# Modulation weight load: two more staging buffers and the bias row folded into the partial sums

A Trainium2 kernel in raw Bass, reviewed for correctness before it was run.

## The reference

~~~python
import jax, jax.numpy as jnp
from jax import lax
import numpy as np
D_MODEL = 1024
BATCH = 1
SEQ = 512
DEPTH = 1
GLA_HEADS = 4
GLA_DK = 64
GLA_DV = 128
GLA_LOWRANK = 16
GLA_GATE_NORM = 16.0
GLA_CHUNK = 64
SWA_HEADS = 8
SWA_KV_HEADS = 2
SWA_HD = 64
WINDOW = 128
ROPE_THETA = 500000.0
ROPE_DIMS = SWA_HD // 4
N_GROUPS = 4
EXPERTS_PER_GROUP = 8
TOP_K_IN_GROUP = 2
D_EXPERT = 256
EPS = 1e-6
GLA_WIDTH = GLA_HEADS * GLA_DV
SWA_WIDTH = SWA_HEADS * SWA_HD
MIX_WIDTH = GLA_WIDTH + SWA_WIDTH
IN_SIZES = (GLA_HEADS * GLA_DK,
            GLA_HEADS * GLA_DK,
            GLA_WIDTH,
            GLA_WIDTH,
            GLA_LOWRANK,
            SWA_WIDTH,
            SWA_KV_HEADS * SWA_HD,
            SWA_KV_HEADS * SWA_HD)
IN_WIDTH = sum(IN_SIZES)
kernel_name = "hymba_gla_swa_sink_hier_moe_adaln"
def rmsnorm(x, g):
    x32 = x.astype(jnp.float32)
    y = x32 * lax.rsqrt(jnp.mean(x32 * x32, axis=-1, keepdims=True) + EPS)
    return y.astype(x.dtype) * g
def rope_tables(positions):
    inv_freq = ROPE_THETA ** (-jnp.arange(0, ROPE_DIMS, 2, dtype=jnp.float32) / ROPE_DIMS)
    ang = positions.astype(jnp.float32)[..., None] * inv_freq
    return jnp.cos(ang)[:, :, None, :], jnp.sin(ang)[:, :, None, :]
def partial_rope(x, cos, sin):
    half = ROPE_DIMS // 2
    x32 = x.astype(jnp.float32)
    x1, x2, rest = x32[..., :half], x32[..., half:ROPE_DIMS], x32[..., ROPE_DIMS:]
    out = jnp.concatenate([x1 * cos - x2 * sin, x2 * cos + x1 * sin, rest], axis=-1)
    return out.astype(x.dtype)
def gla_mixer(q, k, v, g_out, a_low, w_a2, b_a2, gn_gain):
    B, S = q.shape[:2]
    nc, C, H, dk, dv = S // GLA_CHUNK, GLA_CHUNK, GLA_HEADS, GLA_DK, GLA_DV
    f32 = jnp.float32
    log_a = jax.nn.log_sigmoid((a_low @ w_a2 + b_a2).astype(f32)) / GLA_GATE_NORM
    log_a = log_a.reshape(B, nc, C, H, dk)
    qc = q.astype(f32).reshape(B, nc, C, H, dk) * (dk ** -0.5)
    kc = k.astype(f32).reshape(B, nc, C, H, dk)
    vc = v.astype(f32).reshape(B, nc, C, H, dv)
    b = jnp.cumsum(log_a, axis=2)
    b_last = b[:, :, -1:]
    q_dec = qc * jnp.exp(b)
    k_dec = kc * jnp.exp(-b)
    causal = jnp.tril(jnp.ones((C, C), dtype=bool))
    scores = jnp.einsum('bnthd,bnshd->bnhts', q_dec, k_dec)
    scores = jnp.where(causal, scores, 0.0)
    o_intra = jnp.einsum('bnhts,bnshe->bnthe', scores, vc)
    kv = jnp.einsum('bnshd,bnshe->bnhde', kc * jnp.exp(b_last - b), vc)
    decay = jnp.exp(b_last[:, :, 0])
    def step(state, inp):
        kv_n, dec_n = inp
        return dec_n[..., None] * state + kv_n, state
    s0 = jnp.zeros((B, H, dk, dv), f32)
    _, s_prev = lax.scan(step, s0, (jnp.moveaxis(kv, 1, 0), jnp.moveaxis(decay, 1, 0)))
    s_prev = jnp.moveaxis(s_prev, 0, 1)
    o_inter = jnp.einsum('bnthd,bnhde->bnthe', q_dec, s_prev)
    o = (o_intra + o_inter).reshape(B, S, H, dv)
    o = rmsnorm(o, gn_gain)
    o = o * jax.nn.silu(g_out.astype(f32).reshape(B, S, H, dv))
    return o.reshape(B, S, H * dv).astype(q.dtype)
def swa_sink_mixer(q, k, v, sinks, cos, sin):
    B, S = q.shape[:2]
    W, hd, Hkv = WINDOW, SWA_HD, SWA_KV_HEADS
    G = SWA_HEADS // Hkv
    nb = S // W
    q = partial_rope(q.reshape(B, S, SWA_HEADS, hd), cos, sin)
    k = partial_rope(k.reshape(B, S, Hkv, hd), cos, sin)
    qb = q.reshape(B, nb, W, Hkv, G, hd) * (hd ** -0.5)
    kb = k.reshape(B, nb, W, Hkv, hd)
    vb = v.reshape(B, nb, W, Hkv, hd)
    pad = ((0, 0), (1, 0), (0, 0), (0, 0), (0, 0))
    kk = jnp.concatenate([jnp.pad(kb, pad)[:, :-1], kb], axis=2)
    vv = jnp.concatenate([jnp.pad(vb, pad)[:, :-1], vb], axis=2)
    scores = jnp.einsum('bnqkgd,bnskd->bnkgqs', qb, kk).astype(jnp.float32)
    q_pos = jnp.arange(W)[:, None] + W
    k_pos = jnp.arange(2 * W)[None, :]
    rel = q_pos - k_pos
    band = (rel >= 0) & (rel < W)
    blk = jnp.arange(nb)[:, None, None]
    valid = band[None] & ((blk > 0) | (k_pos[None] >= W))
    scores = jnp.where(valid[None, :, None, None], scores, -jnp.inf)
    sink = jnp.broadcast_to(sinks.astype(jnp.float32).reshape(Hkv, G)[None, None, :, :, None, None],
                            scores.shape[:-1] + (1,))
    probs = jax.nn.softmax(jnp.concatenate([scores, sink], axis=-1), axis=-1)[..., :-1]
    out = jnp.einsum('bnkgqs,bnskd->bnqkgd', probs.astype(vv.dtype), vv)
    return out.reshape(B, S, SWA_HEADS * hd)
def hier_moe(h, w_grp, b_grp, w_exp, b_exp, w_gate, w_up, w_down):
    T = h.shape[0]
    grp_logits = (h @ w_grp + b_grp).astype(jnp.float32)
    grp_prob = jax.nn.softmax(grp_logits, axis=-1)
    grp_idx = jnp.argmax(grp_logits, axis=-1)
    grp_gate = jnp.take_along_axis(grp_prob, grp_idx[:, None], axis=1)[:, 0]
    exp_logits = (h @ w_exp + b_exp).astype(jnp.float32).reshape(T, N_GROUPS, EXPERTS_PER_GROUP)
    sel_logits = jnp.take_along_axis(exp_logits, grp_idx[:, None, None], axis=1)[:, 0]
    top_vals, top_idx = lax.top_k(sel_logits, TOP_K_IN_GROUP)
    top_w = jax.nn.softmax(top_vals, axis=-1) * grp_gate[:, None]
    within = jnp.sum(jax.nn.one_hot(top_idx, EXPERTS_PER_GROUP, dtype=jnp.float32) * top_w[..., None], axis=1)
    combine = (jax.nn.one_hot(grp_idx, N_GROUPS, dtype=jnp.float32)[:, :, None] * within[:, None, :]).astype(h.dtype)
    out = jnp.zeros_like(h)
    for gi in range(N_GROUPS):
        a = jnp.einsum('td,edf->tef', h, w_gate[gi])
        u = jnp.einsum('td,edf->tef', h, w_up[gi])
        act = jax.nn.silu(a) * u * combine[:, gi, :, None]
        out = out + jnp.einsum('tef,efd->td', act, w_down[gi])
    return out
def setup_inputs(seed: int = 0) -> dict:
    key = jax.random.key(seed)
    ks = jax.random.split(key, 24)
    D, L = D_MODEL, DEPTH
    nrm = lambda k, shape, s: jax.random.normal(k, shape, jnp.float32) * s
    return {
        "x": nrm(ks[0], (BATCH, SEQ, D), 1.0),
        "c": nrm(ks[1], (BATCH, D), 1.0),
        "positions": (jnp.arange(SEQ, dtype=jnp.int32)[None, :]
                      + jax.random.randint(ks[2], (BATCH, 1), 0, 1024, dtype=jnp.int32)),
        "ada_w": nrm(ks[3], (L, D, 6 * D), D ** -0.5),
        "ada_b": nrm(ks[4], (L, 6 * D), 0.02),
        "norm_mix_g": 1.0 + nrm(ks[5], (L, D), 0.02),
        "w_in": nrm(ks[6], (L, D, IN_WIDTH), D ** -0.5),
        "gla_w_a2": nrm(ks[7], (L, GLA_LOWRANK, GLA_HEADS * GLA_DK), GLA_LOWRANK ** -0.5),
        "gla_b_a2": nrm(ks[8], (L, GLA_HEADS * GLA_DK), 0.02),
        "gla_norm_g": 1.0 + nrm(ks[9], (L, GLA_HEADS, GLA_DV), 0.02),
        "swa_sinks": nrm(ks[10], (L, SWA_HEADS), 0.5),
        "w_out": nrm(ks[11], (L, MIX_WIDTH, D), MIX_WIDTH ** -0.5),
        "norm_ffn_g": 1.0 + nrm(ks[12], (L, D), 0.02),
        "w_grp": nrm(ks[13], (L, D, N_GROUPS), D ** -0.5),
        "b_grp": nrm(ks[14], (L, N_GROUPS), 0.01),
        "w_exp": nrm(ks[15], (L, D, N_GROUPS * EXPERTS_PER_GROUP), D ** -0.5),
        "b_exp": nrm(ks[16], (L, N_GROUPS * EXPERTS_PER_GROUP), 0.01),
        "w_gate": nrm(ks[17], (L, N_GROUPS, EXPERTS_PER_GROUP, D, D_EXPERT), D ** -0.5),
        "w_up": nrm(ks[18], (L, N_GROUPS, EXPERTS_PER_GROUP, D, D_EXPERT), D ** -0.5),
        "w_down": nrm(ks[19], (L, N_GROUPS, EXPERTS_PER_GROUP, D_EXPERT, D), D_EXPERT ** -0.5),
        "final_norm_g": 1.0 + nrm(ks[20], (D,), 0.02),
    }
def reference(x, c, positions, ada_w, ada_b, norm_mix_g, w_in, gla_w_a2, gla_b_a2, gla_norm_g,
              swa_sinks, w_out, norm_ffn_g, w_grp, b_grp, w_exp, b_exp, w_gate, w_up, w_down,
              final_norm_g):
    B, S, D = x.shape
    cos, sin = rope_tables(positions)
    c_act = jax.nn.silu(c)
    split_pts = [int(p) for p in np.cumsum(IN_SIZES)[:-1]]
    for l in range(DEPTH):
        mod = (c_act @ ada_w[l] + ada_b[l])[:, None, :]
        sh_a, sc_a, gt_a, sh_f, sc_f, gt_f = jnp.split(mod, 6, axis=-1)
        h = rmsnorm(x, norm_mix_g[l]) * (1.0 + sc_a) + sh_a
        proj = h @ w_in[l]
        g_q, g_k, g_v, g_g, g_a, s_q, s_k, s_v = jnp.split(proj, split_pts, axis=-1)
        o_gla = gla_mixer(g_q, g_k, g_v, g_g, g_a, gla_w_a2[l], gla_b_a2[l], gla_norm_g[l])
        o_swa = swa_sink_mixer(s_q, s_k, s_v, swa_sinks[l], cos, sin)
        mix = jnp.concatenate([o_gla, o_swa], axis=-1) @ w_out[l]
        x = x + gt_a * mix
        h = rmsnorm(x, norm_ffn_g[l]) * (1.0 + sc_f) + sh_f
        y = hier_moe(h.reshape(B * S, D), w_grp[l], b_grp[l], w_exp[l], b_exp[l],
                     w_gate[l], w_up[l], w_down[l]).reshape(B, S, D)
        x = x + gt_f * y
    return rmsnorm(x, final_norm_g)
_drawn_inputs = setup_inputs
def setup_inputs(seed=0):
    import zlib
    import numpy as np
    out = dict(_drawn_inputs(seed))
    spreads = {}
    factors = {'gla_b_a2': 5.789,
     'gla_norm_g': 7.24,
     'swa_sinks': 17.935,
     'b_grp': 20.055,
     'b_exp': 20.404,
     'final_norm_g': 9.08,
     'norm_ffn_g': 4.301}
    for name, (base, spread) in spreads.items():
        noise = np.random.default_rng([zlib.crc32(name.encode()), seed]).standard_normal(out[name].shape)
        drawn = base * np.exp(spread * noise) if base else spread * noise
        out[name] = __import__('jax').numpy.asarray(drawn.astype(out[name].dtype))
    for name, factor in factors.items():
        out[name] = (out[name] * factor).astype(out[name].dtype)
    return out
~~~

## The kernel before

This version passed the check below.

Parts that the change does not touch are left out, as marked.

~~~python
from contextlib import ExitStack
import numpy as np
import concourse.bass as bass
from concourse import mybir
P = 128
SEQ, D = 512, 1024
NB = SEQ // P
KD = D // P
GH, DK, DV, RANK = 4, 64, 128, 16
CHUNK = 64
SH, SKV, HD = 8, 2, 64
ROPE = HD // 4
HALF = ROPE // 2
THETA = 500000.0
NG, EPG = 4, 8
NE = NG * EPG
F = 256
FC = F // P
EPS = 1e-6
CQ, CK, CV, CG = 0, GH * DK, 2 * GH * DK, 2 * GH * DK + GH * DV
CA = CG + GH * DV
CSQ = CA + RANK
CSK = CSQ + SH * HD
CSV = CSK + SKV * HD
WIN = CSV + SKV * HD
CHUNKS = [(CA, CA + 512), (CA + 512, WIN), (CQ, CV), (CV, CG), (CG, CA)]
NCH = len(CHUNKS)
PARTS = [1, 0, 2, 4, 3, 5]
PC = 512
NPC = 2 * len(PARTS)
KH = KD // 2
TILE = 64
DEEP = SEQ // TILE - 1
ROWS = SEQ
XT = 2 * SEQ // TILE - 1
PAD = 8192
BIG = 1.0e30
SLOTS = 5
OUTS = 4
NT = NE + 1
NP = (NT + 1) // 2
F32, I32, U32 = mybir.dt.float32, mybir.dt.int32, mybir.dt.uint32
ALU = mybir.AluOpType
ACT = mybir.ActivationFunctionType
AX = mybir.AxisListType.X
def _projected(n, first, second, mods=()):
    last = n + 1 == NB
    return ([first, ("gla_decay", n), ("probs_turn", n), second, *mods, ("gla_operands", n)] +
            ([] if last else [("attn_turn", n + 1)]) + [("attn_value", n), ("gla_scores", n)] +
            ([("gate_scale", 0), ("mix_turn", 0)] if last else [("attn_score", n + 1)]) + [("gla_output", n)] +
            ([] if last else [("attn_exp", n + 1)]))
MIXER_ORDER = (
# ... lines 53 to 65 left out
     ("out_proj", 2, 0, 4), ("count", 0), ("places", 0), ("x_turn", 1), ("out_proj", 2, 0, 8), ("rows", 1), ("ids", 0),
     ("mix_turn", 3), ("out_proj", 2, 1, 4), ("router", 1), ("out_proj", 2, 1, 8), ("norm2", 2),
     ("out_proj", 3, 0, 4), ("count", 1), ("places", 1), ("x_turn", 2), ("out_proj", 3, 0, 8), ("rows", 2), ("ids", 1),
     ("router", 2), ("out_proj", 3, 1, 8), ("norm2", 3), ("count", 2), ("x_turn", 3), ("places", 2), ("rows", 3),
     ("router", 3), ("ids", 2), ("count", 3), ("places", 3), ("ids", 3)]
)
FIRST = [0, 2, 1, 3] + list(range(4, NPC))
X_BANK = [4, 5, 6, 3, 4, 5, 6, 4]
SMALL = 16 * 9
CONSTS = 44
TURN = {s: n for n, s in enumerate(s for s in MIXER_ORDER if s[0] in ("proj", "mod"))}
def layer_kernel(nc, x, c, positions, ada_w, ada_b, norm_mix_g, w_in, gla_w_a2, gla_b_a2, gla_norm_g,
                 swa_sinks, w_out, norm_ffn_g, w_grp, b_grp, w_exp, b_exp, w_gate, w_up, w_down,
                 final_norm_g, out):
    h_rows = nc.dram_tensor("h_rows", [SEQ, D], F32, kind="Internal").ap()
    y_rows = nc.dram_tensor("y_rows", [2 * SEQ, D], F32, kind="Internal").ap()
    table = nc.dram_tensor("pair_table", [ROWS * NE, 1], I32, kind="Internal").ap()
    with ExitStack() as ctx:
        def sb(name, shape, dt=F32):
            return ctx.enter_context(nc.sbuf_tensor(name, shape, dt))
        def sem(name):
            return ctx.enter_context(nc.semaphore(name))
        CW = [hi - lo for lo, hi in CHUNKS]
        ring = sb("ring", [P, KD * WIN])
        at_c = {}
        off = 0
        for ch in (3, 4, 2, 0, 1):
            at_c[ch] = off
            off += KD * CW[ch]
        win_sb = [ring[:, at_c[ch]:at_c[ch] + KD * CW[ch]].rearrange("p (k n) -> p k n", k=KD)
                  for ch in range(NCH)]
        wide = sb("wide", [P, KD * D])
        ada_sb = [wide[:, i * KH * PC:(i + 1) * KH * PC].rearrange("p (k n) -> p k n", k=KH) for i in range(3)]
        o_ = 3 * KH * PC
        acc = wide[:, o_:o_ + 2 * PC].rearrange("p (a n) -> p a n", a=2)
        acc2 = wide[:, o_ + 2 * PC:o_ + 3 * PC]
        brow = wide[0:1, o_ + 3 * PC:o_ + 4 * PC]
        wout_sb = wide[:, :].rearrange("p (k n) -> p k n", k=KD)
        xres = sb("xres", [P, NB, D])
        hreg = sb("hreg", [P, KD * SEQ])
        hT = hreg[:, :].rearrange("p (k t) -> p k t", k=KD)
        proj = sb("proj", [P, NB, WIN])
        pflat = proj[:, :, :].rearrange("p b n -> p (b n)")
        scm = proj[:, :, 0:D]
        def shared(ch, start, size):
            return ring[:, at_c[ch] + start:at_c[ch] + start + size]
        probs = shared(0, 0, SH * 2 * P).rearrange("p (h s) -> p h s", h=SH)
        probsT = shared(0, SH * 2 * P, SH * 2 * P).rearrange("p (h c q) -> p h c q", h=SH, c=2)
        ropet = shared(0, 0, 4 * NB * 10 * HALF).rearrange("p (f b h d) -> p f b h d", f=4, b=NB, h=10)
        loga = shared(1, 0, NB * GH * DK).rearrange("p (b n) -> p b n", b=NB)
        lexp = shared(1, NB * GH * DK, NB * GH * DK).rearrange("p (b n) -> p b n", b=NB)
        gqT = shared(1, 1024, 512).rearrange("p (h t) -> p h t", h=GH)
        gqTm = shared(1, 1536, 512).rearrange("p (h t) -> p h t", h=GH)
        ebr = shared(2, 0, 512)
        enb = shared(2, 512, 256)
        krem = shared(2, 768, 256)
        qdup = shared(2, 1024, 512).rearrange("p (h c d) -> p h c d", h=GH, c=2)
        krm = shared(2, 1536, 512).rearrange("p (h c d) -> p h c d", h=GH, c=2)
        gkT = shared(2, 2048, 256).rearrange("p (h t) -> p h t", h=2)
        aT = shared(2, 2304, 512).rearrange("p (h t) -> p h t", h=GH)
        state = shared(2, 2816, 512).rearrange("p (h v) -> p h v", h=GH)
        kdec = shared(2, 3328, 256)
        osq = shared(2, 3584, 512)
        early = sb("early", [P, 2 * D])
        gt_a, mo_t = early[:, 0:D], early[:, D:2 * D]
        spare = sb("spare", [P, D])
        gt_f = sb("gt_f", [P, D])
        gla_g = sb("gla_g", [P, GH * DV])
        turned = sb("turned", [P, 4 * P + SKV * NB * P])
        sqT = turned[:, 0:4 * P].rearrange("p (h t) -> p h t", h=4)
        skT = turned[:, 4 * P:].rearrange("p (v b t) -> p v b t", v=SKV, b=NB)
        lowT = spare[0:32, 0:SEQ]
        wa2 = sb("wa2", [RANK + 1, GH * DK])
        fin_g = spare
        gt_fh = gt_f[:, 0:D // 2]
        ident = sb("ident", [P, P])
        causal = sb("causal", [P, P])
        u16 = sb("u16", [P, P])
        r16 = sb("r16", [P, P])
        ind16 = sb("ind16", [P, 2])
        blockm = sb("blockm", [P, P])
        band = sb("band", [P, 2 * P])
        ones = sb("ones", [P, P])
        ccol = sb("ccol", [P, KD])
        csil = sb("csil", [P, KD])
        mcol = sb("mcol", [P, 4, KD])
        ssq = sb("ssq", [P, 16])
        rstd = sb("rstd", [P, 16])
        halfm = sb("halfm", [P, 4])
        posi = sb("posi", [P, NB], I32)
        freq = sb("freq", [P, HALF])
        ang = sb("ang", [P, 3, NB * HALF])
        trig = sb("trig", [P, 2, NB * HALF])
        sinks = sb("sinks", [P, SH])
        sm = sb("sm", [P, 6, SH])
        dec = sb("dec", [P, 8])
        ps = [ctx.enter_context(nc.psum_tensor(f"ps{i}", [P, 512], F32)) for i in range(8)]
        consts, chain, c_in, x_in0 = (
            sem(n) for n in ('consts', 'chain', 'c_in', 'x_in0'))
        x_in1, x_in2, x_in3, pos_in = (
            sem(n) for n in ('x_in1', 'x_in2', 'x_in3', 'pos_in'))
        gain_in, small_in, ada_in0, ada_in1 = (
            sem(n) for n in ('gain_in', 'small_in', 'ada_in0', 'ada_in1'))
        ada_in2, brow_in, win_in0, win_in1 = (
            sem(n) for n in ('ada_in2', 'brow_in', 'win_in0', 'win_in1'))
        win_in2, win_in3, win_in4, wout_in = (
            sem(n) for n in ('win_in2', 'win_in3', 'win_in4', 'wout_in'))
        silu_e, ssq_ready, mean1_ready, rstd1_ready = (
            sem(n) for n in ('silu_e', 'ssq_ready', 'mean1_ready', 'rstd1_ready'))
        xs_ready, ada_rows, bias_added, acc_ready = (
            sem(n) for n in ('xs_ready', 'ada_rows', 'bias_added', 'acc_ready'))
        mod_col, col_vec, x_turned, h_dve = (
            sem(n) for n in ('mod_col', 'col_vec', 'x_turned', 'h_dve'))
        h_act = sem('h_act')
        turn_ready, turn_free, ang_ready, trig_ready = (
            sem(n) for n in ('turn_ready', 'turn_free', 'ang_ready', 'trig_ready'))
        rope_done, low_turned, low_ready, logit_ready = (
            sem(n) for n in ('rope_done', 'low_turned', 'low_ready', 'logit_ready'))
        logit_copied, negabs_ready, negabs_exp, ln_ready = (
            sem(n) for n in ('logit_copied', 'negabs_ready', 'negabs_exp', 'ln_ready'))
        loga_ready = sem('loga_ready')
        attn_turned, attn_copied, scores_ready, scores_masked = (
            sem(n) for n in ('attn_turned', 'attn_copied', 'scores_ready', 'scores_masked'))
        rowmax_ready, probs_ready, probs_scaled, probs_turned = (
            sem(n) for n in ('rowmax_ready', 'probs_ready', 'probs_scaled', 'probs_turned'))
        probs_copied, values_ready, attn_out = (
            sem(n) for n in ('probs_copied', 'values_ready', 'attn_out'))
        gla_logs, gla_exps, gla_ops, gla_turned = (
            sem(n) for n in ('gla_logs', 'gla_exps', 'gla_ops', 'gla_turned'))
        gla_q_copied, gla_k_copied, gla_scored, gla_masked = (
            sem(n) for n in ('gla_q_copied', 'gla_k_copied', 'gla_scored', 'gla_masked'))
        gla_kv, gla_state, gla_out, gla_squared = (
            sem(n) for n in ('gla_kv', 'gla_state', 'gla_out', 'gla_squared'))
        gla_mean, gla_rstd, gla_normed, gate_ready = (
            sem(n) for n in ('gla_mean', 'gla_rstd', 'gla_normed', 'gate_ready'))
        gate_scaled = sem('gate_scaled')
        mix_turned, mix_copied, out_proj_done, x1_done = (
            sem(n) for n in ('mix_turned', 'mix_copied', 'out_proj_done', 'x1_done'))
        squares2, mean2, rstd2, xn_ready = (
            sem(n) for n in ('squares2', 'mean2', 'rstd2', 'xn_ready'))
        h_st0, h_st1, h_st2, h_st3 = (
            sem(n) for n in ('h_st0', 'h_st1', 'h_st2', 'h_st3'))
        x1_turned, x1_copied, bias_ready, bias_out = (
            sem(n) for n in ('x1_turned', 'x1_copied', 'bias_ready', 'bias_out'))
        ids_ops, ids_summed, bias_summed = (
            sem(n) for n in ('ids_ops', 'ids_summed', 'bias_summed'))
        logits_ready, logits_read, pairs_marked, places_ready = (
# ... lines 213 to 242 left out
        w_out_v = w_out.rearrange("l (k p) n -> p (l k) n", p=P)
        ada_v = ada_w.rearrange("l (p k) n -> p (l k) n", k=KD)
        x_v = x.rearrange("a (b p) d -> (a b) p d", p=P)
        out_v = out.rearrange("a (b p) d -> (a b) p d", p=P)
# ... lines 247 to 249 left out
        PART = KD * F
        part = [[ring[:, (3 * i + a) * PART:(3 * i + a + 1) * PART] for a in range(3)] for i in range(3)]
        part += [[wide[:, a * PART:(a + 1) * PART] for a in range(3)]]
        part += [[hreg[:, 0:PART], early[:, :], wide[:, 3 * PART:4 * PART]]]
        wg_sb = [t[0].rearrange("p (k f) -> p k f", k=KD) for t in part]
        wu_sb = [t[1].rearrange("p (k f) -> p k f", k=KD) for t in part]
# ... lines 256 to 269 left out
        NR = NG + NE
# ... lines 271 to 287 left out
        depths = rt[:, 940:940 + DEEP]
        extra_i = rt[:, 948:949].bitcast(I32)
        xtile_i = rt[:, 950:950 + 2 * XT].bitcast(I32).rearrange("p (a n) -> p a n", a=2)
        scat_ids = rt[:, 672:672 + NE].bitcast(I32)
        gath_ids = rt[:, 704:704 + NP].bitcast(I32)
        xids = rt[:, 724:728].bitcast(I32)
        xrun = rt[:, 736:736 + 4 * NE].rearrange("p (a n) -> p a n", a=4)
        xcol = rt[:, 864:864 + 4 * XT].rearrange("p (a n) -> p a n", a=4)
        EOFF = [0]
        def take(n):
            EOFF[0] += n
            return pflat[:, EOFF[0] - n:EOFF[0]]
        hg = [take(D) for i in range(2)]
        heT = [take(KD * P).rearrange("p (k t) -> p k t", k=KD) for i in range(2)]
        eo = [take(D // 2) for i in range(OUTS)]
        sg = [take(F)[TILE:P, :] for i in range(2)]
        eact = [take(F)[0:TILE, :] for i in range(2)]
        eactT = [take(FC * TILE).rearrange("p (c t) -> p c t", c=FC) for i in range(2)]
        xmask = take(XT * NE).rearrange("p (t n) -> p t n", t=XT)
        xdeep = take(DEEP * NE).rearrange("p (n m) -> p n m", n=NE)
        assert EOFF[0] <= NB * WIN
        padt = shared(1, 2048, ROWS * NE // P // 2).bitcast(I32)
        y_sb = [[ring[:, (2 * b + r) * D:(2 * b + r + 1) * D] for r in range(2)] for b in range(NB)]
        x_in = [x_in0, x_in1, x_in2, x_in3]
        y_in = [[y_in0, y_in1, y_in2, y_in3], x_in]
        block = ctx.enter_context(nc.Block())
        def bc(ap, shape):
            return ap.broadcast_to(shape)
        def score_place(h):
            return 3 + h % 2 + 2 * (h // 4), (h // 2 % 2) * 256
        def bank_of(stage):
            return stage[2] if stage[0:2] == ("proj", 0) else TURN[stage] % 2
        def logit_bank(b):
            return 3 if b else 7
        def place_bank(b):
            return 2 if b % 2 == 0 else 7
        def trig_b(i):
            return trig[:, i, :].rearrange("p (b d) -> p b d", b=NB).unsqueeze(2).broadcast_to([P, NB, 10, HALF])
        @block.sync
        def _(sp):
            sp.dma_start(ccol[:, :], c.rearrange("a (p k) -> (a p) k", k=KD)).then_inc(c_in, 16)
            ada_sem = [ada_in0, ada_in1, ada_in2]
            def piece(i):
                col = PARTS[i // 2] * D + (i % 2) * PC
                n = FIRST.index(i)
                for kh in range(2):
                    q = 2 * n + kh
                    if q >= 3:
                        sp.wait_ge(ada_rows, KH * (q - 2))
                    sp.dma_start(ada_sb[q % 3], ada_v[:, kh * KH:(kh + 1) * KH, col:col + PC])\
                        .then_inc(ada_sem[q % 3], 16)
                if n >= 1:
                    sp.wait_ge(bias_added, n)
                sp.dma_start(brow, ada_b[0:1, col:col + PC]).then_inc(brow_in, 16)
            def win(ch):
                lo, hi = CHUNKS[ch]
                sp.dma_start(win_sb[ch], w_in_v[:, :, lo:hi])\
                    .then_inc([win_in0, win_in1, win_in2, win_in3, win_in4][ch], 16)
            piece(0)
            for b in range(NB):
                sp.dma_start(xres[:, b, :], x_v[b]).then_inc(x_in[b], 16)
            piece(2)
            win(0)
            piece(1)
            piece(3)
            win(1)
            for i in range(4, 8):
                piece(i)
            win(2)
            piece(8)
            piece(9)
            win(3)
            piece(10)
            win(4)
            piece(11)
            sp.wait_ge(turn_ready, TURN[("mod", NPC - 1)] + 1)
            sp.dma_start(wout_sb[:, 0:4, :], w_out_v[:, 0:4, :]).then_inc(wout_in, 16)
            for kv in range(SKV):
                sp.dma_start(wout_sb[kv * HD:(kv + 1) * HD, 4:8, :],
                             w_out[0, GH * DV + kv * 4 * HD:GH * DV + (kv + 1) * 4 * HD, :]
                             .rearrange("(j d) n -> d j n", d=HD)).then_inc(wout_in, 16)
            def gates(e, u):
                sp.dma_start(part[u][0], gate_v[e]).then_inc(w_sem[u], 16)
                sp.dma_start(part[u][1], up_v[e]).then_inc(w_sem[u], 16)
            def downs(e, u):
                sp.dma_start(wd_sb[u], down_v[e]).then_inc(wd_sem[u], 16)
            def places_of(e, at, n):
                with nc.allow_non_contiguous_dma("one id a place"):
                    for a in range(2):
                        sp.dma_start(xids[a * TILE:(a + 1) * TILE, 0:1],
# ... lines 378 to 407 left out
                sp.wait_ge(e_down, n - SLOTS + 1)
                downs(n if n < NE else first, n % SLOTS)
            extra = sp.value_load(extra_i[0:1, 0:1], min_val=0, max_val=XT)
            with sp.If(extra > 1):
                sp.wait_ge(e_down, NT)
                sp.wait_ge(xidx_ready, 3)
                sp.sem_inc(ov_free, 1)
                with sp.Fori(1, extra) as m:
                    e = sp.value_load(xtile_i[0:1, 0, bass.ds(m, 1)], min_val=0, max_val=NE - 1)
                    at = sp.value_load(xtile_i[0:1, 1, bass.ds(m, 1)], min_val=0, max_val=DEEP * TILE * NE)
                    sp.wait_ge(ov_free, m + 0)
                    gates(e, NT % SLOTS)
                    downs(e, NT % SLOTS)
                    places_of(e, at, m)
                sp.wait_ge(ov_free, extra + 0)
                sp.sem_inc(ov_done, 1)
            for i in range(OUTS):
                sp.wait_ge(scat[i], 16 * len(range(i, NT, OUTS)))
            for b in range(NB):
                for r in range(2):
                    sp.dma_start(y_sb[b][r], y_rows[r * SEQ + b * P:r * SEQ + (b + 1) * P, :])\
                        .then_inc(y_in[r][b], 16)
            for b in range(NB):
                for i in range(2):
                    cols = slice(512 * i, 512 * (i + 1))
                    sp.wait_ge(ynorm, 2 * b + i + 1)
                    sp.dma_start(out_v[b][:, cols], xres[:, b, cols]).then_inc(out_done, 16)
            sp.wait_ge(out_done, 16 * 2 * NB)
        @block.gpsimd
        def _(pool):
            n_const = [0]
            def made(ins, wait=True):
                n_const[0] += 1
                ins.then_inc(consts, 1)
                if wait:
                    pool.wait_ge(consts, n_const[0])
            made(pool.memset(halfm[:, :], -0.5))
            made(pool.memset(ones[:, :], 1.0))
            made(pool.memset(ident[:, :], 0.0))
            made(pool.affine_select(out=ident[:, :], in_=ident[:, :], compare_op=ALU.not_equal, fill=1.0, base=0,
                                    pattern=[[-1, P]], channel_multiplier=1))
            for i in range(HALF):
                made(pool.memset(freq[:, i:i + 1], float(np.float32(THETA) ** np.float32(-2.0 * i / ROPE))), False)
            made(pool.memset(lowT[:, :], 1.0), False)
            for t, v in ((causal, 1.0), (u16, 1.0 / 16), (r16, 1.0 / 16), (blockm, 0.0), (ind16, 0.0),
                         (band, 0.0), (ustrict, 1.0)):
                made(pool.memset(t[:, :], v))
            for t in (causal, u16):
                made(pool.affine_select(out=t[:, :], in_=t[:, :], compare_op=ALU.is_ge, fill=0.0, base=0,
                                        pattern=[[1, P]], channel_multiplier=-1))
                made(pool.memset(t[0:CHUNK, CHUNK:P], 0.0))
            made(pool.affine_select(out=r16[:, :], in_=r16[:, :], compare_op=ALU.is_ge, fill=0.0, base=-1,
                                    pattern=[[-1, P]], channel_multiplier=1))
            made(pool.memset(r16[CHUNK:P, 0:CHUNK], 0.0))
            made(pool.affine_select(out=ustrict[:, :], in_=ustrict[:, :], compare_op=ALU.is_ge, fill=0.0, base=-1,
                                    pattern=[[1, P]], channel_multiplier=-1))
            made(pool.memset(blockm[0:CHUNK, 0:CHUNK], 1.0))
            made(pool.memset(blockm[CHUNK:P, CHUNK:P], 1.0))
            made(pool.memset(ind16[0:CHUNK, 0:1], 1.0 / 16))
            made(pool.memset(ind16[CHUNK:P, 1:2], 1.0 / 16))
            made(pool.affine_select(out=band[:, 0:P], in_=band[:, 0:P], compare_op=ALU.is_ge, fill=-BIG, base=-1,
                                    pattern=[[1, P]], channel_multiplier=-1))
            made(pool.affine_select(out=band[:, P:2 * P], in_=band[:, P:2 * P], compare_op=ALU.is_ge, fill=-BIG,
                                    base=0, pattern=[[-1, P]], channel_multiplier=1))
            imp = dict(allow_small_or_imprecise_dtypes=True)
            made(pool.iota(ekey[:, :], pattern=[[-1, NE]], base=NE, channel_multiplier=0, **imp))
            made(pool.iota(gkey[:, :], pattern=[[-1, NG]], base=NG, channel_multiplier=0, **imp))
            made(pool.memset(halves[:, 0:1], 1.0))
            made(pool.memset(halves[0:TILE, 0:1], 0.0))
            made(pool.memset(halves[:, 1:2], 2.0 * PAD + 1.0))
            made(pool.memset(halves[0:TILE, 1:2], 2.0 * PAD))
            made(pool.iota(pair_i[:, :], pattern=[[P, 2 * NB]], base=0, channel_multiplier=1))
            made(pool.iota(qplace[:, :], pattern=[[0, 2], [1, TILE]], base=0, channel_multiplier=0, **imp))
            made(pool.iota(pairv[:, :, 0:2], pattern=[[P, NB], [0, 2]], base=-PAD, channel_multiplier=1, **imp))
            made(pool.iota(pairv[:, :, 2:4], pattern=[[P, NB], [0, 2]], base=-PAD, channel_multiplier=1, **imp))
            made(pool.tensor_scalar(pairv[:, :, 3:4], pairv[:, :, 3:4], float(SEQ), None, ALU.add))
            assert n_const[0] == CONSTS, n_const[0]
            def power(o, i, ready, n, done):
                pool.wait_ge(ready, n)
# ... lines 487 to 501 left out
            for st in MIXER_ORDER:
                if st[0] == "gla_output":
                    power(4, 4, gla_mean, st[1] + 1, gla_rstd)
                elif st[0] == "norm2":
                    power(8 + st[1], 1, mean2, st[1] + 1, rstd2)
                elif st[0] == "places" and st[1] < NB - 1:
                    record(st[1])
                elif st == ("out_proj", 3, 0, 4):
# ... lines 510 to 551 left out
            for n in range(NT):
                if n % 2 == 0 and n // 2 + 3 < NP:
                    gather_pair(n // 2 + 3)
                if n == NE:
# ... lines 556 to 584 left out
        def _(act):
            act.wait_ge(c_in, 16)
            act.activation(csil[:, :], ccol[:, :], ACT.Exp, scale=-1.0).then_inc(silu_e, 1)
            def few(o, i):
                act.dma_start(o, i).then_inc(small_in, 16)
            with nc.allow_non_contiguous_dma("column and broadcast loads of small vectors"):
                act.dma_start(posi[:, :], positions.rearrange("a (b p) -> p (a b)", p=P)).then_inc(pos_in, 16)
                act.dma_start(mcol[:, 2, :], norm_mix_g.rearrange("l (k p) -> p (l k)", p=P)).then_inc(gain_in, 16)
# ... lines 593 to 598 left out
            for b in range(NB):
                act.activation(scm[:, b, :], xres[:, b, :], ACT.Identity, scale=rstd[:, b:b + 1])\
                    .then_inc(xs_ready, 1)
            for k in range(1, KD, 2):
                act.wait_ge(col_vec, k // 4 + 1)
# ... lines 604 to 619 left out
            for st in MIXER_ORDER:
                kind = st[0]
                if kind in ("proj", "mod"):
# ... lines 623 to 630 left out
                    else:
                        i = st[1]
                        bank, half = ps[bank_of(st)], slice((i % 2) * PC, (i % 2 + 1) * PC)
                        rows = slice((i % 2) * TILE, (i % 2 + 1) * TILE)
                        if PARTS[i // 2] == 2:
# ... lines 636 to 711 left out
                elif kind == "out_proj":
                    b, i, ks = st[1:]
                    if ks < KD:
                        continue
                    if b == 0 and i == 0:
                        act.wait_ge(bias_summed, 1)
                    cols = slice(512 * i, 512 * (i + 1))
# ... lines 719 to 755 left out
            def hidden(e, u):
                act.wait_ge(e_act_turned, e + 1)
                act.activation(eactT[u % 2], ps[6 + u % 2][:, 0:FC * TILE].rearrange("p (c t) -> p c t", c=FC),
                               ACT.Copy).then_inc(e_act_copied, 1)
            turn(0, 0)
            for n in range(NT):
                silu(n, n)
                if n % 2 and (n + 1) // 2 < NP:
                    turn((n + 1) // 2, (n + 1) // 2 % 2)
                hidden(n, n)
            act.wait_ge(extra_ready, 1)
            extra = act.value_load(extra_i[0:1, 0:1], min_val=0, max_val=XT)
            with act.If(extra > 1):
                with act.Fori(1, extra) as m:
                    turn(m + NP - 1, NP % 2)
                    silu(m + NT - 1, NT)
                    hidden(m + NT - 1, NT)
            act.wait_ge(squares2, 2 * NB)
            act.dma_start(fin_g[:, :], final_norm_g.unsqueeze(0).broadcast_to([P, D])).then_inc(fg_in, 16)
            for b in range(NB):
                for i in range(2):
                    cols = slice(512 * i, 512 * (i + 1))
                    act.wait_ge(y2_added, 2 * b + i + 1)
                    act.activation(y_sb[b][0][:, cols], xres[:, b, cols], ACT.Square, scale=D ** -0.5,
                                   accum_out=ssq[:, 8 + 4 * i + b:9 + 4 * i + b]).then_inc(y_squared, 1)
        @block.vector
        def _(dve):
            links = [0]
            def link(ins):
                links[0] += 1
                ins.then_inc(chain, 1)
                dve.wait_ge(chain, links[0])
            dve.wait_ge(silu_e, 1)
            link(dve.tensor_scalar(csil[:, :], csil[:, :], 1.0, None, ALU.add))
            link(dve.reciprocal(csil[:, :], csil[:, :]))
            link(dve.tensor_tensor(csil[:, :], csil[:, :], ccol[:, :], ALU.mult))
            ada_sem = [ada_in0, ada_in1, ada_in2]
            def piece(i):
                n = FIRST.index(i)
                a = acc[:, n % 2, :]
                if i >= 6:
                    last = i - 2 if PARTS[(i - 2) // 2] not in (3, 4) else (i - 2) // 2 * 2 + 1
                    dve.wait_ge(turn_ready, TURN[("mod", last)] + 1)
                elif n >= 2:
                    dve.wait_ge(mod_col, n - 1)
                for k in range(KD):
                    q = 2 * n + k // KH
                    if k % KH == 0:
                        dve.wait_ge(ada_sem[q % 3], 16 * (q // 3 + 1))
                    w = ada_sb[q % 3][:, k % KH, :]
                    to = a if k % 2 == 0 else acc2
                    if k == 1 and n >= 1:
                        dve.wait_ge(acc_ready, n)
                    if k < 2:
                        dve.tensor_scalar(to, w, csil[:, k:k + 1], None, ALU.mult).then_inc(ada_rows, 1)
                    else:
                        dve.wait_ge(ada_rows, KD * n + k - 1)
                        dve.scalar_tensor_tensor(out=to, in0=w, scalar=csil[:, k:k + 1], in1=to,
                                                 op0=ALU.mult, op1=ALU.add).then_inc(ada_rows, 1)
                dve.wait_ge(brow_in, 16 * (n + 1))
                dve.wait_ge(ada_rows, KD * n + KD - 1)
                dve.tensor_tensor(a[0:1, :], a[0:1, :], brow, ALU.add).then_inc(bias_added, 1)
                dve.wait_ge(ada_rows, KD * (n + 1))
                dve.wait_ge(bias_added, n + 1)
                dve.tensor_tensor(a, a, acc2, ALU.add).then_inc(acc_ready, 1)
            piece(0)
            dve.wait_ge(ssq_ready, NB)
            dve.tensor_scalar(ssq[:, 0:NB], ssq[:, 0:NB], 1.0 / D, EPS, ALU.mult, ALU.add).then_inc(mean1_ready, 1)
            for half in range(2):
                if half == 0:
                    piece(2)
                    dve.wait_ge(gain_in, 16)
                else:
                    piece(1)
                    piece(3)
                cols = slice(4 * half, 4 * half + 4)
                dve.wait_ge(mod_col, 2 * half + 2)
                link(dve.tensor_copy(mcol[:, 0:2, cols],
                                     ps[7][:, 0:2 * KD].rearrange("p (a k) -> p a k", a=2)[:, :, cols]))
                dve.scalar_tensor_tensor(out=mcol[:, 3, cols], in0=mcol[:, 0, cols], scalar=1.0, in1=mcol[:, 2, cols],
                                         op0=ALU.add, op1=ALU.mult).then_inc(col_vec, 1)
                dve.wait_ge(col_vec, half + 1)
                for k in (4 * half, 4 * half + 2):
                    dve.wait_ge(x_turned, k + 1)
                    dve.tensor_scalar(hT[:, k, :], ps[X_BANK[k]][:, :], mcol[:, 3, k:k + 1], mcol[:, 1, k:k + 1],
                                      ALU.mult, ALU.add).then_inc(h_dve, 1)
            dve.wait_ge(consts, CONSTS)
            dve.wait_ge(pos_in, 16)
            a3 = [ang[:, i, :].rearrange("p (b d) -> p b d", b=NB) for i in range(3)]
            link(dve.tensor_copy(trig[:, 0, 0:NB], posi[:, :]))
            link(dve.tensor_tensor(a3[0], trig[:, 0, 0:NB].unsqueeze(2).broadcast_to([P, NB, HALF]),
                                   freq[:, :].unsqueeze(1).broadcast_to([P, NB, HALF]), ALU.mult))
            magic = 1.5 * 2 ** 23
            link(dve.tensor_scalar(ang[:, 1, :], ang[:, 0, :], float(1 / (2 * np.pi)), magic, ALU.mult, ALU.add))
            link(dve.tensor_scalar(ang[:, 1, :], ang[:, 1, :], -magic, None, ALU.add))
            for part in (6.25, 0.03125, 0.001953125, float(2 * np.pi - 6.283203125)):
                link(dve.scalar_tensor_tensor(out=ang[:, 0, :], in0=ang[:, 1, :], scalar=-part, in1=ang[:, 0, :],
                                              op0=ALU.mult, op1=ALU.add))
            link(dve.tensor_scalar(ang[:, 0, :], ang[:, 0, :], 3.1415925, -3.1415925, ALU.min, ALU.max))
            link(dve.tensor_scalar(ang[:, 1, :], ang[:, 0, :], -1.0, None, ALU.mult))
            link(dve.tensor_tensor(ang[:, 1, :], ang[:, 1, :], ang[:, 0, :], ALU.min))
            dve.tensor_scalar(ang[:, 1, :], ang[:, 1, :], float(np.pi / 2), None, ALU.add).then_inc(ang_ready, 1)
            col = lambda o: rt[:, o:o + NB]
            by_block = lambda o: rt[:, o:o + NB * NE].rearrange("p (b n) -> p b n", b=NB)
            eg = rt[:, 0:NB * NG].rearrange("p (b n) -> p b n", b=NB)
            gmax, gate, t1, t2, e12 = col(16), col(20), col(24), col(28), col(32)
            cnt, oh1, oh2 = by_block(64), by_block(192), by_block(320)
            ohs = rt[:, 192:192 + 2 * NB * NE].rearrange("p (r b n) -> p r b n", r=2, b=NB)
# ... lines 864 to 866 left out
            def kbest(b, r):
                return rt[:, 640 + NB * r + b:641 + NB * r + b]
            two = rt[:, 512:512 + 2 * NE].rearrange("p (r n) -> p r n", r=2)
            gk, kmax = rt[:, 576:576 + NG], rt[:, 608:609]
# ... lines 871 to 1104 left out
            def list_extras():
# ... lines 1106 to 1123 left out
                link(dve.tensor_reduce(gate, eg, AX, ALU.add))
                link(dve.tensor_scalar(col(36), e12, 1.0, None, ALU.add))
                link(dve.tensor_tensor(col(36), col(36), gate, ALU.mult))
                link(dve.reciprocal(topw[:, 0, :], col(36)))
                dve.tensor_tensor(topw[:, 1, :], topw[:, 0, :], e12, ALU.mult)
            def turn(n, i):
# ... lines 1130 to 1142 left out
            for n in range(NT):
                product(n, n)
                if n % 2 and (n + 1) // 2 < NP:
                    turn((n + 1) // 2, (n + 1) // 2 % 2)
                if n:
# ... lines 1148 to 1189 left out
        def _(pe):
# ... lines 1191 to 1195 left out
            def sum_columns(i):
                n = FIRST.index(i)
                pe.wait_ge(acc_ready, n + 1)
                for j in range(4):
                    o = (i // 2) * KD + (i % 2) * 4 + j
# ... lines 1201 to 1203 left out
            def project(st, ks):
                ch, b = st[1:]
                for k in ks:
                    mm = pe.matmul(ps[bank_of(st)][:, 0:CW[ch]], hT[:, k, b * P:(b + 1) * P], win_sb[ch][:, k, :],
                                   start=k == 0, stop=k == KD - 1)
                return mm
            sum_columns(0)
            pe.wait_ge(xs_ready, NB)
            for k in range(4):
                turn_x(k)
# ... lines 1214 to 1230 left out
            for st in MIXER_ORDER:
                kind = st[0]
                if kind == "proj":
                    ch, b = st[1:]
                    r = TURN[st]
                    if b == 0 and ch >= 1:
                        pe.wait_ge([win_in0, win_in1, win_in2, win_in3, win_in4][ch], 16)
                    if r >= 2 and ch >= 1:
                        pe.wait_ge(turn_free, r - 1)
                    done = 0 if ch else 4 if b else 7
                    project(st, range(done, KD)).then_inc(turn_ready, 1)
                elif kind == "mod":
# ... lines 1243 to 1245 left out
                    if PARTS[i // 2] in (3, 4):
                        pe.wait_ge(acc_ready, i + 1)
                        for k in range(KD):
                            mm = pe.matmul(bank[:, k:k + 1],
                                           acc.rearrange("p a n -> p (a n)").rearrange("p (q k) -> p k q", k=KD)[:, k, :],
                                           ones[:, 0:1], start=True, stop=True)
                    else:
                        pe.wait_ge(acc_ready, i + 1)
                        mm = pe.matmul(bank[:, :], ones[:, :], acc[:, i % 2, :], start=True, stop=True)
                    mm.then_inc(turn_ready, 1)
# ... lines 1256 to 1412 left out
                elif kind == "ids":
# ... lines 1414 to 1417 left out
                    for r in range(2):
                        mm = pe.matmul(ps[4][:, 0:2 * NE], marks[:, b % 2, r, :], named[:, b % 2, r, :],
                                       start=b == 0 and r == 0, stop=b == NB - 1 and r == 1)
                    mm.then_inc(ids_summed, 1)
                elif kind == "gla_output":
# ... lines 1423 to 1486 left out
            for n in range(NT):
# ... lines 1488 to 1490 left out
                gate_up(2 + n % 2, n % SLOTS, heT[n // 2 % 2][:, :, (n % 2) * TILE:(n % 2 + 1) * TILE], e_gate_up,
                        4 * (n // 2) + 1 if n % 2 == 0 else 0)
                if n % 2 and (n + 1) // 2 < NP:
                    turn((n + 1) // 2, (n + 1) // 2 % 2, (n + 1) // 4 + 1)
                if n:
# ... lines 1496 to 1516 left out
_INS = ["x", "c", "positions", "ada_w", "ada_b", "norm_mix_g", "w_in", "gla_w_a2", "gla_b_a2", "gla_norm_g",
        "swa_sinks", "w_out", "norm_ffn_g", "w_grp", "b_grp", "w_exp", "b_exp", "w_gate", "w_up", "w_down",
        "final_norm_g"]
def kernel(**inputs):
# ... lines 1521 to 1524 left out
    for name in _INS:
        a = np.ascontiguousarray(inputs[name])
        arrays[f"in_{name}"] = a
        args.append(nc.dram_tensor(f"in_{name}", a.shape, mybir.dt.from_np(a.dtype), kind="ExternalInput").ap())
    out = nc.dram_tensor("out_x", [1, SEQ, D], F32, kind="ExternalOutput").ap()
    layer_kernel(nc, *args, out)
    r = run_bass_kernel_spmd(nc, [arrays], core_ids=[0])
    return r.results[0]["out_x"]
~~~

## The change

The adaLN modulation streams `ada_w` in half-pieces through three staging buffers and adds the bias row in a separate one-partition VectorE instruction per piece. The change lends two idle column ranges of `proj` to the first pass, so five half-pieces can be issued before SyncE has to wait for VectorE to free a staging buffer; later half-pieces rotate through the original three buffers. The bias row becomes a 128-partition operand, zero outside partition 0, that is added in the k = 1 multiply-add. This removes one VectorE instruction per piece and the semaphore `bias_added`.

~~~diff
--- before.py
+++ after.py
@@ -98,16 +98,18 @@
         ada_sb = [wide[:, i * KH * PC:(i + 1) * KH * PC].rearrange("p (k n) -> p k n", k=KH) for i in range(3)]
         o_ = 3 * KH * PC
         acc = wide[:, o_:o_ + 2 * PC].rearrange("p (a n) -> p a n", a=2)
         acc2 = wide[:, o_ + 2 * PC:o_ + 3 * PC]
-        brow = wide[0:1, o_ + 3 * PC:o_ + 4 * PC]
+        brow = wide[:, o_ + 3 * PC:o_ + 4 * PC]
         wout_sb = wide[:, :].rearrange("p (k n) -> p k n", k=KD)
         xres = sb("xres", [P, NB, D])
         hreg = sb("hreg", [P, KD * SEQ])
         hT = hreg[:, :].rearrange("p (k t) -> p k t", k=KD)
         proj = sb("proj", [P, NB, WIN])
         pflat = proj[:, :, :].rearrange("p b n -> p (b n)")
         scm = proj[:, :, 0:D]
+        ada_sb += [proj[:, :, D + i * PC:D + (i + 1) * PC] for i in range(2)]
+        assert KH == NB
         def shared(ch, start, size):
             return ring[:, at_c[ch] + start:at_c[ch] + start + size]
         probs = shared(0, 0, SH * 2 * P).rearrange("p (h s) -> p h s", h=SH)
         probsT = shared(0, SH * 2 * P, SH * 2 * P).rearrange("p (h c q) -> p h c q", h=SH, c=2)
@@ -167,14 +169,16 @@
         gain_in, small_in, ada_in0, ada_in1 = (
             sem(n) for n in ('gain_in', 'small_in', 'ada_in0', 'ada_in1'))
         ada_in2, brow_in, win_in0, win_in1 = (
             sem(n) for n in ('ada_in2', 'brow_in', 'win_in0', 'win_in1'))
+        ada_in3, ada_in4, brow_set = (
+            sem(n) for n in ('ada_in3', 'ada_in4', 'brow_set'))
         win_in2, win_in3, win_in4, wout_in = (
             sem(n) for n in ('win_in2', 'win_in3', 'win_in4', 'wout_in'))
         silu_e, ssq_ready, mean1_ready, rstd1_ready = (
             sem(n) for n in ('silu_e', 'ssq_ready', 'mean1_ready', 'rstd1_ready'))
-        xs_ready, ada_rows, bias_added, acc_ready = (
-            sem(n) for n in ('xs_ready', 'ada_rows', 'bias_added', 'acc_ready'))
+        xs_ready, ada_rows, acc_ready = (
+            sem(n) for n in ('xs_ready', 'ada_rows', 'acc_ready'))
         mod_col, col_vec, x_turned, h_dve = (
             sem(n) for n in ('mod_col', 'col_vec', 'x_turned', 'h_dve'))
         h_act = sem('h_act')
         turn_ready, turn_free, ang_ready, trig_ready = (
@@ -320,26 +324,34 @@
         def logit_bank(b):
             return 3 if b else 7
         def place_bank(b):
             return 2 if b % 2 == 0 else 7
+        def ada_buf(q):
+            return q if q < 5 else (q - 5) % 3
+        def ada_use(q):
+            return 1 if q < 5 else (q - 5) // 3 + 2
         def trig_b(i):
             return trig[:, i, :].rearrange("p (b d) -> p b d", b=NB).unsqueeze(2).broadcast_to([P, NB, 10, HALF])
         @block.sync
         def _(sp):
             sp.dma_start(ccol[:, :], c.rearrange("a (p k) -> (a p) k", k=KD)).then_inc(c_in, 16)
-            ada_sem = [ada_in0, ada_in1, ada_in2]
+            ada_sem = [ada_in0, ada_in1, ada_in2, ada_in3, ada_in4]
             def piece(i):
                 col = PARTS[i // 2] * D + (i % 2) * PC
                 n = FIRST.index(i)
                 for kh in range(2):
                     q = 2 * n + kh
-                    if q >= 3:
+                    if q >= 8:
                         sp.wait_ge(ada_rows, KH * (q - 2))
-                    sp.dma_start(ada_sb[q % 3], ada_v[:, kh * KH:(kh + 1) * KH, col:col + PC])\
-                        .then_inc(ada_sem[q % 3], 16)
+                    elif q >= 5:
+                        sp.wait_ge(ada_rows, KH * (q - 4))
+                    sp.dma_start(ada_sb[ada_buf(q)], ada_v[:, kh * KH:(kh + 1) * KH, col:col + PC])\
+                        .then_inc(ada_sem[ada_buf(q)], 16)
                 if n >= 1:
-                    sp.wait_ge(bias_added, n)
-                sp.dma_start(brow, ada_b[0:1, col:col + PC]).then_inc(brow_in, 16)
+                    sp.wait_ge(ada_rows, KD * (n - 1) + 2)
+                else:
+                    sp.wait_ge(brow_set, 1)
+                sp.dma_start(brow[0:1, :], ada_b[0:1, col:col + PC]).then_inc(brow_in, 16)
             def win(ch):
                 lo, hi = CHUNKS[ch]
                 sp.dma_start(win_sb[ch], w_in_v[:, :, lo:hi])\
                     .then_inc([win_in0, win_in1, win_in2, win_in3, win_in4][ch], 16)
@@ -440,8 +452,9 @@
                 n_const[0] += 1
                 ins.then_inc(consts, 1)
                 if wait:
                     pool.wait_ge(consts, n_const[0])
+            pool.memset(brow, 0.0).then_inc(brow_set, 1)
             made(pool.memset(halfm[:, :], -0.5))
             made(pool.memset(ones[:, :], 1.0))
             made(pool.memset(ident[:, :], 0.0))
             made(pool.affine_select(out=ident[:, :], in_=ident[:, :], compare_op=ALU.not_equal, fill=1.0, base=0,
@@ -788,9 +801,9 @@
             dve.wait_ge(silu_e, 1)
             link(dve.tensor_scalar(csil[:, :], csil[:, :], 1.0, None, ALU.add))
             link(dve.reciprocal(csil[:, :], csil[:, :]))
             link(dve.tensor_tensor(csil[:, :], csil[:, :], ccol[:, :], ALU.mult))
-            ada_sem = [ada_in0, ada_in1, ada_in2]
+            ada_sem = [ada_in0, ada_in1, ada_in2, ada_in3, ada_in4]
             def piece(i):
                 n = FIRST.index(i)
                 a = acc[:, n % 2, :]
                 if i >= 6:
@@ -800,24 +813,24 @@
                     dve.wait_ge(mod_col, n - 1)
                 for k in range(KD):
                     q = 2 * n + k // KH
                     if k % KH == 0:
-                        dve.wait_ge(ada_sem[q % 3], 16 * (q // 3 + 1))
-                    w = ada_sb[q % 3][:, k % KH, :]
+                        dve.wait_ge(ada_sem[ada_buf(q)], 16 * ada_use(q))
+                    w = ada_sb[ada_buf(q)][:, k % KH, :]
                     to = a if k % 2 == 0 else acc2
-                    if k == 1 and n >= 1:
-                        dve.wait_ge(acc_ready, n)
-                    if k < 2:
+                    if k == 0:
                         dve.tensor_scalar(to, w, csil[:, k:k + 1], None, ALU.mult).then_inc(ada_rows, 1)
+                    elif k == 1:
+                        if n >= 1:
+                            dve.wait_ge(acc_ready, n)
+                        dve.wait_ge(brow_in, 16 * (n + 1))
+                        dve.scalar_tensor_tensor(out=to, in0=w, scalar=csil[:, k:k + 1], in1=brow,
+                                                 op0=ALU.mult, op1=ALU.add).then_inc(ada_rows, 1)
                     else:
                         dve.wait_ge(ada_rows, KD * n + k - 1)
                         dve.scalar_tensor_tensor(out=to, in0=w, scalar=csil[:, k:k + 1], in1=to,
                                                  op0=ALU.mult, op1=ALU.add).then_inc(ada_rows, 1)
-                dve.wait_ge(brow_in, 16 * (n + 1))
-                dve.wait_ge(ada_rows, KD * n + KD - 1)
-                dve.tensor_tensor(a[0:1, :], a[0:1, :], brow, ALU.add).then_inc(bias_added, 1)
                 dve.wait_ge(ada_rows, KD * (n + 1))
-                dve.wait_ge(bias_added, n + 1)
                 dve.tensor_tensor(a, a, acc2, ALU.add).then_inc(acc_ready, 1)
             piece(0)
             dve.wait_ge(ssq_ready, NB)
             dve.tensor_scalar(ssq[:, 0:NB], ssq[:, 0:NB], 1.0 / D, EPS, ALU.mult, ALU.add).then_inc(mean1_ready, 1)
~~~

## The check

The check is the build for the chip, then a run in the instruction-level simulator with its race detector on. The run must end, and the outputs must be finite and agree with the reference within bounds. The ways it can end:

A. it passes
B. a data race: two accesses to the same memory (SBUF, PSUM or DRAM) that nothing orders, a PSUM bank conflict among them
C. a semaphore race: a wait that different increments can meet, or an increment or clear that is not ordered with a wait and can change what the wait sees
D. deadlock or hang: instructions wait on each other for ever, whether the build finds the cycle, the simulator stops, or the run times out
E. NaN or inf turns up in an output or on the way
F. wrong values: finite, but they differ from the reference by more than the check allows
G. a read of memory that was never written or still holds another tile's data, or an access out of bounds
H. the build refuses the kernel: no space, an operand or instruction that the hardware rules do not allow, or a check of the builder such as low-precision accumulation
I. the chip stops the program with an error

## The review, before the run

**Buffer rotation.** `ada_buf` maps q = 0..4 to buffers 0..4, then q = 5, 6, 7, 8 to 0, 1, 2, 0.
- For q = 5, 6, 7 the earlier owner is q-5. Its rows end at count 4(q-4), which is the wait `KH * (q - 4)`.
- From q = 8 the owner is q-3, whose rows end at 4(q-2), again the wait used.
- `ada_use` gives 1 on the first pass, 2 for q = 5..7 and 3 for q = 8..10. This matches the increments of 16 on each semaphore.
- Buffers 3 and 4 are filled once. A refill is issued only after VectorE has passed the wait for the previous fill, so no two DMAs share a semaphore in flight.

**Borrowed `proj` columns.** Buffer 3 is columns 1024..1535 and buffer 4 is 1536..2047; WIN is 2320.
- The shape is [128, 4, 512], and `assert KH == NB` holds because both are 4.
- `scm` uses columns 0..1023, so the scaled x rows do not overlap.
- Projection chunk 0 is evicted into 1536..2047 and chunk 4 into 1024..1535. Each needs a finished projection and so hT for k = 7. That hT waits for `col_vec` 2, which VectorE raises after all of `piece(1)` and `piece(3)`.
- VectorE reads the borrowed buffers in pieces n = 1 and n = 2, and each piece ends with `dve.wait_ge(ada_rows, KD * (n + 1))`. The reads are therefore ordered before any eviction.
- The DMAs for q = 3 and 4 have no wait, so they need those columns untouched at the start. The early Square pass is in lines left out. If its scratch output lay at column 1024 or above, there would be a race. `scm` is the natural scratch, but this cannot be confirmed here.

**Bias row.** `brow` now spans columns 7680..8191 of `wide` on all partitions, just after `acc2`.
- GpSimd zeroes it first. SyncE waits on `brow_set` before the first row DMA, and VectorE waits on `brow_in`, so the zeros are ordered transitively and partitions 1..127 are never unwritten.
- The rewrite for piece n waits for `KD * (n - 1) + 2`. That count is reached when the k = 1 instruction of piece n-1, the only reader of `brow`, completes.
- The ones matmul sums partitions, so the bias enters once. The column-form matmul for parts 3 and 4 also sums over p.
- The later `wout_sb` load waits for the last `mod` matmul, which follows every `brow` read.

**Deadlock.** VectorE now needs the bias at k = 1 instead of after k = 7, and SyncE issues that row after q = 2n+1.
- From q = 8, issuing q = 2n+1 needs `ada_rows` ≥ 8n-4. VectorE at k = 1 of piece n has already raised 8n+1.
- The row's own wait is 8n-6, which is lower still.
- For n = 0 the only wait is the memset, GpSimd's first instruction. For n = 2, q = 5 needs 4 and the row needs 10, both reached by the end of piece 1.
- SyncE's waits are nowhere else stronger than before.

**Accumulators.** The k = 1 write to `acc2` still waits on `acc_ready` ≥ n. The k = 3 instruction waits for 8n+2, so the biased `acc2` is complete. The final add waits for all eight rows, which covers the dropped `bias_added` wait.

**Counts and build.** `ada_rows` still rises by 8 per piece. The new memset bypasses `made`, so the `CONSTS` assertion is unaffected. No SBUF is added, and the net gain is two semaphores. Operands all start at partition 0 in fp32. No visible use of `bias_added` remains.

**Numerics.** Only the fp32 addition order changes, by rounding. A flipped expert choice is very unlikely.

The least trusted place is the early use of `proj` columns 1024..2047 in code not shown.

A 91%, B 4%, C 1%, D 1%, E 0.5%, F 1%, G 0.5%, H 1%, I 0%

Forecast: A.

## The result

The version passed the check. It also gave the right result on a Trainium2 chip.

## An earlier try

An earlier version of this change failed with a data race:

~~~text
RaceCondition: Single-core race (core 0)
WRITE(wide) without proper synchronization with prior op READ(wide) which is DVE instruction #5, but this WRITE is only synchronized with DVE instructions through #4. The current op is SDMA packets on HWDGE queue of SP (qSPDynamicHW) engines 0 (#10 on engine 0).
Prior Instruction I-1333 : DVE TensorScalarPtr wait:S[brow_in]>=16 out=[dt.float32@wide_set+7168:[[8192, 128], [1, 512]]] in=[dt.float32@wide_set+512:[[8192, 128], [1, 512]], dt.float32@csil_set+1:[[8, 128], [1, 1]], dt.float32@wide_set+7680:[[8192, 128], [1, 512]]] op0=AluOpType.mult reverse0=False op1=AluOpType.add reverse1=False apply_transpose=False is_tensor_scalar_addr=False is_scalar_tensor_tensor=True is_tensor_tensor_scan=False negate_second_output=False  update:S[ada_rows]++1
Current Instruction I-64 :  SP DMACopy wait:S[bias_added]>=1 out=[dt.float32@wide_set+7680:[[8192, 1], [1, 512]]] in=[dt.float32@in_ada_b_set:[[512, 1], [1, 512]]] queue=qSPDynamicHW mode=Copy oob_is_err=True cce_op=AluOpType.bypass single_packet=False ant_dge_precooked=True  update:S[brow_in]+=16
~~~

From that version to this one:

~~~diff
--- before.py
+++ after.py
@@ -170,20 +170,20 @@
             sem(n) for n in ('gain_in', 'small_in', 'ada_in0', 'ada_in1'))
         ada_in2, brow_in, win_in0, win_in1 = (
             sem(n) for n in ('ada_in2', 'brow_in', 'win_in0', 'win_in1'))
         ada_in3, ada_in4, brow_set = (
             sem(n) for n in ('ada_in3', 'ada_in4', 'brow_set'))
         win_in2, win_in3, win_in4, wout_in = (
             sem(n) for n in ('win_in2', 'win_in3', 'win_in4', 'wout_in'))
         silu_e, ssq_ready, mean1_ready, rstd1_ready = (
             sem(n) for n in ('silu_e', 'ssq_ready', 'mean1_ready', 'rstd1_ready'))
-        xs_ready, ada_rows, bias_added, acc_ready = (
-            sem(n) for n in ('xs_ready', 'ada_rows', 'bias_added', 'acc_ready'))
+        xs_ready, ada_rows, acc_ready = (
+            sem(n) for n in ('xs_ready', 'ada_rows', 'acc_ready'))
         mod_col, col_vec, x_turned, h_dve = (
             sem(n) for n in ('mod_col', 'col_vec', 'x_turned', 'h_dve'))
         h_act = sem('h_act')
         turn_ready, turn_free, ang_ready, trig_ready = (
             sem(n) for n in ('turn_ready', 'turn_free', 'ang_ready', 'trig_ready'))
         rope_done, low_turned, low_ready, logit_ready = (
             sem(n) for n in ('rope_done', 'low_turned', 'low_ready', 'logit_ready'))
         logit_copied, negabs_ready, negabs_exp, ln_ready = (
             sem(n) for n in ('logit_copied', 'negabs_ready', 'negabs_exp', 'ln_ready'))
@@ -341,19 +341,19 @@
                 for kh in range(2):
                     q = 2 * n + kh
                     if q >= 8:
                         sp.wait_ge(ada_rows, KH * (q - 2))
                     elif q >= 5:
                         sp.wait_ge(ada_rows, KH * (q - 4))
                     sp.dma_start(ada_sb[ada_buf(q)], ada_v[:, kh * KH:(kh + 1) * KH, col:col + PC])\
                         .then_inc(ada_sem[ada_buf(q)], 16)
                 if n >= 1:
-                    sp.wait_ge(bias_added, n)
+                    sp.wait_ge(ada_rows, KD * (n - 1) + 2)
                 else:
                     sp.wait_ge(brow_set, 1)
                 sp.dma_start(brow[0:1, :], ada_b[0:1, col:col + PC]).then_inc(brow_in, 16)
             def win(ch):
                 lo, hi = CHUNKS[ch]
                 sp.dma_start(win_sb[ch], w_in_v[:, :, lo:hi])\
                     .then_inc([win_in0, win_in1, win_in2, win_in3, win_in4][ch], 16)
             piece(0)
             for b in range(NB):
@@ -821,20 +821,18 @@
                         dve.tensor_scalar(to, w, csil[:, k:k + 1], None, ALU.mult).then_inc(ada_rows, 1)
                     elif k == 1:
                         if n >= 1:
                             dve.wait_ge(acc_ready, n)
                         dve.wait_ge(brow_in, 16 * (n + 1))
                         dve.scalar_tensor_tensor(out=to, in0=w, scalar=csil[:, k:k + 1], in1=brow,
                                                  op0=ALU.mult, op1=ALU.add).then_inc(ada_rows, 1)
                     else:
                         dve.wait_ge(ada_rows, KD * n + k - 1)
-                        if k == 2:
-                            dve.sem_inc(bias_added, 1)
                         dve.scalar_tensor_tensor(out=to, in0=w, scalar=csil[:, k:k + 1], in1=to,
                                                  op0=ALU.mult, op1=ALU.add).then_inc(ada_rows, 1)
                 dve.wait_ge(ada_rows, KD * (n + 1))
                 dve.tensor_tensor(a, a, acc2, ALU.add).then_inc(acc_ready, 1)
             piece(0)
             dve.wait_ge(ssq_ready, NB)
             dve.tensor_scalar(ssq[:, 0:NB], ssq[:, 0:NB], 1.0 / D, EPS, ALU.mult, ALU.add).then_inc(mean1_ready, 1)
             for half in range(2):
                 if half == 0:
~~~

## Which parts matter

Each of these was run through the same check:

- the change without its part at lines 444 to 792 (from `made(pool.memset(halfm[:, :], -0.5))`) of the kernel before: was refused by the build ("IndexError: list index out of range /   line 1542, in kernel: layer_kernel(nc, *args, out) /   line 793, in layer_kernel: @block.vector")

## Why

The row buffer `brow` decides this change, and the earlier try shows how narrow the margin is. `brow` has one reader, the k = 1 `dve.scalar_tensor_tensor(... in1=brow ...)`, and one repeated writer, SyncE's row DMA.

**What failed before.** The earlier try signalled SyncE with `dve.sem_inc(bias_added, 1)` at k = 2. Before that came `dve.wait_ge(ada_rows, KD * n + k - 1)`, which for k = 2 is 8n + 1. That count is met by the k = 0 row alone, so the signal promised nothing about the k = 1 read.

The report agrees. Three `csil` instructions come first in VectorE's code, then k = 0 and k = 1, so k = 1 is the fifth. The tool names instruction #5 as the reader, with input `wide_set+7680`. It says the DMA is ordered only through #4. The Trainium skill's PSUM page gives the general rule: a sequencer-only increment is not a completion signal for an engine instruction before it.

**What holds now.** SyncE waits with `sp.wait_ge(ada_rows, KD * (n - 1) + 2)`. Both increments up to that count are attached to the rows k = 0 and k = 1. VectorE takes instructions in order, so the second increment belongs to the reader itself. With `+ 1` instead of `+ 2` the old hole would return (not run).

**Staging rotation.** Half-piece q = 8 refills buffer 0, last held by q = 5, whose four rows bring `ada_rows` to 24. The wait `KH * (q - 2)` is 24. The form used for q = 5 to 7, `KH * (q - 4)`, would give 16 and let the DMA overwrite rows still to be read (not run).

On the reading side `ada_use(6)` is 2, a wait for 32. The old `q // 3 + 1` would fail before that: at q = 3 it gives 2, a wait for 32 on `ada_in3`, whose buffer is filled once. VectorE would stand at k = 4 of n = 1 for ever (not run).

**Bias needed earlier.** VectorE waits for `brow_in` at k = 1 of piece n. SyncE reaches that row DMA after q = 2n + 1, which from q = 8 needs 8n - 4, and the row itself needs 8n - 6. Both counts come from earlier pieces, so these waits close no cycle.

**Zeros.** The ones matmul sums all partitions, so partitions 1 to 127 of `brow` must be zero. `pool.memset(brow, 0.0).then_inc(brow_set, 1)` writes them. SyncE waits for `brow_set` before its first row, and VectorE waits for that row.

**Borrowed `proj` columns.** Buffers 3 and 4 are read in the second half of n = 1 and the first half of n = 2. Both pieces end before `col_vec` reaches 2, which the last four hT slices need and so every finished projection.

**What the evidence leaves open.** The one run with a part removed was refused with `IndexError: list index out of range`. The removed part holds both the memset and VectorE's five-entry `ada_sem` list, and a three-entry list cannot be indexed with 3. So that run tests the list and says nothing of the memset. Where the early Square pass writes its scratch is in lines left out; only the passing race check speaks for it.

## On a chip

The result states that this version also gave the right result on a Trainium2 chip. The ordering rests on the code's completion increments and their waits; a right output on a chip does not by itself show that every access is ordered under other timing.

## The review in hindsight

The forecast was right. The deciding step was on the row buffer: "That count is reached when the k = 1 instruction of piece n-1, the only reader of `brow`, completes." This is the exact ordering that the earlier try lacked, and the review derived it from the count.

One link was left unsaid there. The k = 2 row waits only for 8n + 1, so a count of 8n + 2 proves k = 1 complete only because VectorE works in order.

The least trust went to `proj` columns 1024 to 2047 at the start. That was a fair place, since the lines that would close it are left out. The buffer that had failed in the earlier try was `brow`, where a wait for one count less would leave the read unordered (not run).

## What to carry to other kernels

When an instruction that carried a semaphore is removed, attach the release to the instruction that is now the last reader, or wait for a count that cannot be reached without that reader's own increment. A sequencer-only increment covers only what the waits or explicit drains before it covered; here it missed the read by one instruction. When a rotation gets a longer first pass, recompute for each q the earlier owner's last row and the fill number. When a run with a part left out fails, check which line of the part caused it before reading anything into the other lines.
